# A change to a kernel

A Trainium2 kernel in Tile. Each change is traced through the code before it is run; then its result is given, and at the end why.

## The inputs

From the reference program:

~~~python
D_MODEL = 2048
BATCH = 1
SEQ = 128
DEPTH = 1
DEC_BATCH = 1
DEC_SEQ = 128
PAST_LEN = 128
GRID_W = 64
HEAD_DIM = 128
A_HEADS = 8
A_KV_HEADS = 2
A_GROUP = A_HEADS // A_KV_HEADS
A_WINDOW = 128
BLOCK = 128
B_HEADS = 8
NA_ROWS_MAX = 8
NA_COLS = 16
D_FF = 4 * D_MODEL
ROPE_THETA = 10000.0
EPS = 1e-6
NEG = -1e30
Q_BLOCK = 128
A_Q = A_HEADS * HEAD_DIM
A_KV = A_KV_HEADS * HEAD_DIM
B_QKV = B_HEADS * HEAD_DIM
SPLIT_POINTS = (A_Q, A_Q + A_KV, A_Q + 2 * A_KV, A_Q + 2 * A_KV + B_QKV,
                A_Q + 2 * A_KV + 2 * B_QKV, A_Q + 2 * A_KV + 3 * B_QKV,
                A_Q + 2 * A_KV + 3 * B_QKV + D_MODEL)
IN_WIDTH = A_Q + 2 * A_KV + 3 * B_QKV + 2 * D_MODEL
SCALE = HEAD_DIM ** -0.5
kernel_name = "hybrid_dit_window_gqa_natten_prefix_step"
_drawn_inputs = setup_inputs
def setup_inputs(seed: int = 0) -> dict:
    key = jax.random.key(seed)
    ks = jax.random.split(key, 24)
    f32 = jnp.float32
    def nrm(k, shape, scale):
        return jax.random.normal(k, shape, f32) * scale
    return {
        "x_prompt": nrm(ks[0], (BATCH, SEQ, D_MODEL), 1.0),
        "x_sample": nrm(ks[1], (DEC_BATCH, DEC_SEQ, D_MODEL), 1.0),
        "cache_a_k": nrm(ks[2], (DEC_BATCH, DEPTH, PAST_LEN, A_KV_HEADS, HEAD_DIM), 1.0),
        "cache_a_v": nrm(ks[3], (DEC_BATCH, DEPTH, PAST_LEN, A_KV_HEADS, HEAD_DIM), 1.0),
        "cache_b_k": nrm(ks[4], (DEC_BATCH, DEPTH, PAST_LEN, B_HEADS, HEAD_DIM), 1.0),
        "cache_b_v": nrm(ks[5], (DEC_BATCH, DEPTH, PAST_LEN, B_HEADS, HEAD_DIM), 1.0),
        "c": nrm(ks[6], (DEC_BATCH, D_MODEL), 1.0),
        "c_ctx": nrm(ks[7], (D_MODEL,), 1.0),
        "norm1_w": 1.0 + nrm(ks[8], (DEPTH, D_MODEL), 0.01),
        "norm2_w": 1.0 + nrm(ks[9], (DEPTH, D_MODEL), 0.01),
        "w_ada": nrm(ks[10], (DEPTH, D_MODEL, 6 * D_MODEL), D_MODEL ** -0.5),
        "b_ada": nrm(ks[11], (DEPTH, 6 * D_MODEL), 0.01),
        "w_in": nrm(ks[12], (DEPTH, D_MODEL, IN_WIDTH), D_MODEL ** -0.5),
        "q_norm_a": 1.0 + nrm(ks[13], (DEPTH, HEAD_DIM), 0.01),
        "k_norm_a": 1.0 + nrm(ks[14], (DEPTH, HEAD_DIM), 0.01),
        "q_norm_b": 1.0 + nrm(ks[15], (DEPTH, HEAD_DIM), 0.01),
        "k_norm_b": 1.0 + nrm(ks[16], (DEPTH, HEAD_DIM), 0.01),
        "sink_a": nrm(ks[17], (DEPTH, A_HEADS), 0.5),
        "rpb_b": nrm(ks[18], (DEPTH, B_HEADS, 2 * NA_ROWS_MAX - 1, 2 * NA_COLS - 1), 0.1),
        "w_br_a": nrm(ks[19], (DEPTH, A_Q, D_MODEL), A_Q ** -0.5),
        "w_br_b": nrm(ks[20], (DEPTH, B_QKV, D_MODEL), B_QKV ** -0.5),
        "w_out": nrm(ks[21], (DEPTH, D_MODEL, D_MODEL), D_MODEL ** -0.5),
        "w_up": nrm(ks[22], (DEPTH, D_MODEL, D_FF), D_MODEL ** -0.5),
        "w_down": nrm(ks[23], (DEPTH, D_FF, D_MODEL), D_FF ** -0.5),
    }
def setup_inputs(seed=0):
    import zlib
    import numpy as np
    out = dict(_drawn_inputs(seed))
    spreads = {}
    factors = {'cache_a_k': 2.736,
     'norm1_w': 6.395,
     'norm2_w': 32.191,
     'b_ada': 3.235,
     'q_norm_a': 8.0,
     'k_norm_a': 5.731,
     'q_norm_b': 8.0,
     'k_norm_b': 5.521,
     'sink_a': 8.0,
     'rpb_b': 8.0,
     'cache_a_v': 8.0,
     'cache_b_k': 8.0,
     'cache_b_v': 8.0}
    for name, (base, spread) in spreads.items():
        noise = np.random.default_rng([zlib.crc32(name.encode()), seed]).standard_normal(out[name].shape)
        drawn = base * np.exp(spread * noise) if base else spread * noise
        out[name] = __import__('jax').numpy.asarray(drawn.astype(out[name].dtype))
    for name, factor in factors.items():
        out[name] = (out[name] * factor).astype(out[name].dtype)
    return out
~~~

## The kernel

This version passes the check below.

~~~python
from contextlib import ExitStack
import numpy as np
import concourse.bass as bass
import concourse.tile as tile
from concourse import mybir
from concourse._compat import with_exitstack
from concourse.masks import make_identity
F32 = mybir.dt.float32
F32R = mybir.dt.float32r
BF16 = mybir.dt.bfloat16
AF = mybir.ActivationFunctionType
OP = mybir.AluOpType
AX = mybir.AxisListType
P = 128
D = 2048
KC = D // P
HD = 128
NH = 8
GRID_W = 64
NA_COLS = 16
DFF = 8192
EPS = 1e-6
NEG = -1e30
SCALE = HD ** -0.5
GEN = 48
JOB_GAP = 5
JOB_AT = (0, 1, 3, 6, 8)
POST_AT = {("kvA", 0): -3, ("qA", 0): 0, ("qA", 1): 3, ("kB", 0): 6, ("qB", 0): 9, ("kB", 1): 13, ("qB", 1): 17}
LA = 4
T_AT = (4, 4)
PREP_IN = (4, 6)
LA_OUT = {3: 3, 4: 2, 5: 2, 6: 2, 7: 2, 8: 2}
RL = 4
G1_AT, G1_GAP = 12, 5
SS_AT, SS_GAP = 2, 3.2
PIECES = [[2 * i, 2 * i + 1] for i in range(8)]
G2_GAP = 6
CHUNKS = [2, 2, 2, 2, 4, 4]
ADA_AT = [None, 3, 12, 20, 26, 31, 40, 48]
XS_AT = {1: 6, 2: 16, 3: 34}
COL = {"qA": 0, "kvA": 1024, "qB": 1536, "kB": 2560, "vB": 3584, "gA": 4608, "gB": 6656}
@with_exitstack
def tile_hybrid_step(ctx: ExitStack, tc: tile.TileContext, a):
    nc = tc.nc
    ctx.enter_context(tc.manual_schedule())
    cp = ctx.enter_context(tc.tile_pool(name="consts", bufs=1))
    gp = ctx.enter_context(tc.tile_pool(name="gen", bufs=GEN))
    sp = ctx.enter_context(tc.tile_pool(name="small", bufs=6))
    pacc = ctx.enter_context(tc.tile_pool(name="pacc", bufs=4, space=bass.MemoryType.PSUM))
    paux = ctx.enter_context(tc.tile_pool(name="paux", bufs=4, space=bass.MemoryType.PSUM))
    act, dve, pe, pool, sync = nc.scalar, nc.vector, nc.tensor, nc.gpsimd, nc.sync
    def G(name, dt=F32):
        return gp.tile([P, 1024], dt, name=name, tag="g")
    def SM(n, name):
        return sp.tile([P, 32], F32, name=name, tag="s", bufs=14)[:, :n]
    def bank(name, pool_=None):
        return (pool_ or paux).tile([P, 512], F32, name=name, tag="b")
    def copy(out, in_):
        act.activation(out, in_, AF.Copy)
    def split(hi, lo, full):
        copy(hi, full)
        dve.tensor_tensor(lo, full, hi.bitcast(F32), op=OP.subtract)
    cols = cp.tile([P, 160], F32, name="cols")
    act.dma_start(cols, a["cols"])
    xnT = [G(f"xnT{g}").rearrange("p (k s t) -> p k s t", k=4, s=2) for g in range(4)]
    for g in range(4):
        sync.dma_start(xnT[g].rearrange("p k s t -> p (k s t)"), a["xT"][g])
    baT = cols[:, 32:128].rearrange("p (a k) -> p a k", k=KC)
    nwT = cols[:, 128:160].rearrange("p (a k) -> p a k", k=KC)
    wm = G("wm", BF16)[:, 0:512]
    dve.memset(wm, 0.0)
    def warm(n):
        ps = bank("ps_warm")
        for _ in range(n):
            pe.matmul(ps, wm[:, 0:P], wm, start=True, stop=True)
    onef = cp.tile([P, P], F32, name="onef")
    dve.memset(onef, 1.0)
    pw = cp.tile([P, 64], F32, name="pw")
    pool.memset(pw, -0.5)
    cpad = cp.tile([P, KC, 32], F32, name="cpad")
    pool.memset(cpad, 0.0)
    ident = cp.tile([P, P], F32, name="ident")
    make_identity(nc, ident)
    first = SM(1, "first")
    act.activation(first, pw[:, 0:1], AF.Sigmoid)
    def rsqrt(out, in_, add):
        n = in_.shape[-1]
        t = SM(n, "rs")
        pool.tensor_scalar(t, in_, add, None, op0=OP.add)
        pool.tensor_tensor(out, t, pw[:, :n], op=OP.pow)
    ones = cp.tile([P, P], F32R, name="ones")
    dve.tensor_copy(ones, onef)
    warm(10)
    ps_ss = bank("ps_ss")
    def square_x(g, eng):
        sq = G("sq")
        full = xnT[g].rearrange("p k s t -> p (k s t)")
        for e, c in eng:
            if e == "A":
                act.activation(sq[:, c], full[:, c], AF.Square)
            else:
                dve.tensor_tensor(sq[:, c], full[:, c], full[:, c], op=OP.mult)
        for i in range(8):
            pe.matmul(ps_ss[:, i % 2:i % 2 + 1], sq[:, P * i:P * i + P], onef[:, 0:1], start=g == 0 and i == 0,
                      stop=g == 3 and i == 7)
    lo_, hi_ = slice(0, 512), slice(512, 1024)
    square_x(0, [("A", lo_), ("D", hi_)])
    warm(2)
    sg = SM(32, "sg")
    act.activation(sg, cols[:, 0:32], AF.Sigmoid)
    dve.tensor_tensor(cpad[:, :, 0:2].rearrange("p k s -> p s k"),
                      cols[:, 0:32].rearrange("p (s k) -> p s k", s=2),
                      sg.rearrange("p (s k) -> p s k", s=2), op=OP.mult)
    for g in range(1, 4):
        square_x(g, [("A", lo_), ("D", hi_)])
    r = SM(2, "r")
    dve.tensor_scalar(r, ps_ss[:, 0:2], 1.0 / D, EPS, op0=OP.mult, op1=OP.add)
    pool.tensor_tensor(r, r, pw[:, 0:2], op=OP.pow)
    rD, rB = cp.tile([P, 2, P], F32, name="rD"), cp.tile([P, 256], F32, name="rB")
    ps_r = bank("ps_r")[:, 0:256]
    for s in range(2):
        dve.tensor_scalar(rD[:, s, :], ident, r[:, s:s + 1], None, op0=OP.mult)
    pe.matmul(ps_r, onef, rD.rearrange("p s t -> p (s t)"), start=True, stop=True)
    copy(rB, ps_r)
    def x_scale(g, k0=0, k1=4):
        v = xnT[g][:, k0:k1].rearrange("p k s t -> p k (s t)")
        dve.tensor_tensor(v, v, rB.unsqueeze(1).to_broadcast([P, k1 - k0, 256]), op=OP.mult)
    def wsrc(w, k0, c0):
        return w[k0 // 2, c0 // 512]
    wsteps = []
    cal = {}
    def at(i, fn):
        cal.setdefault(i, []).append(fn)
    pre = {}
    loads = []
    def load_at(i, fn):
        loads.append((i, len(loads), fn))
    def add_step(src, mm, key, half=0):
        st = {"half": half, "mm": mm, "key": key, "i": len(wsteps)}
        wsteps.append(st)
        def load():
            st["raw"] = G("raw")
            sync.dma_start(st["raw"], src)
        load_at(st["i"] - LA, load)
    def add_w(w, k0, c0, mm, key):
        for half in range(2):
            add_step(wsrc(w, k0 + 2 * half, c0), mm, key, half)
    def prep_hi(st):
        st["hi"] = G("wH", F32R)
        copy(st["hi"], st["raw"])
    def prep_lo(st, k):
        if k == 0:
            st["lo"] = G("wL", F32R)
        c = slice(512 * k, 512 * k + 512)
        dve.tensor_tensor(st["lo"][:, c], st["raw"][:, c], st["hi"].bitcast(F32)[:, c], op=OP.subtract)
    def prep(st):
        if "hi" not in st:
            prep_hi(st)
        if "lo" not in st:
            st["lo"] = G("wL", F32R)
            dve.tensor_tensor(st["lo"], st["raw"], st["hi"].bitcast(F32), op=OP.subtract)
        st.pop("raw")
        st["hl"] = tuple(st.pop(n).rearrange("p (k n) -> p k n", k=2) for n in ("hi", "lo"))
    prep_next = [0]
    def prep_to(end):
        while prep_next[0] < min(len(wsteps), end):
            prep(wsteps[prep_next[0]])
            prep_next[0] += 1
    la_at = {}
    def run():
        loads.sort(key=lambda x: x[:2])
        for st in wsteps:
            while loads and loads[0][0] <= st["i"] + RL:
                loads.pop(0)[2]()
            for j in sorted(j for j in pre if j <= st["i"]):
                for fn in pre.pop(j):
                    fn()
            prep_to(st["i"] + la_at.get(st["i"], LA) + 1)
            st["mm"](st)
            st["hl"] = None
            for fn in cal.pop(st["i"], []):
                fn()
    def mm3(acc, stat, st, first, last, order=(0, 1)):
        wh, wl = st["hl"]
        for k in range(2):
            kk = 2 * st["half"] + k
            for tb in order:
                sh, sl = stat(kk, tb)
                f, l = first and k == 0, last and k == 1
                pe.matmul(acc[tb], sh, wh[:, k, :], start=f, stop=False)
                pe.matmul(acc[tb], sh, wl[:, k, :], start=False, stop=False)
                pe.matmul(acc[tb], sl, wh[:, k, :], start=False, stop=l)
    def ada_load(box, part, c0, kq):
        for i in range(2):
            box[kq, i] = G("araw").rearrange("p (k n) -> p k n", k=2)
            sync.dma_start(box[kq, i].rearrange("p k n -> p (k n)"), a["w_gate"][part // 3, 2 * kq + i, c0 // 512])
    def pair_load(box, nsub, fb):
        for q in range(4):
            box[fb, q] = G("araw")
            sync.dma_start(box[fb, q], a["w_pair"][nsub, fb][:, 1024 * q:1024 * q + 1024])
    def pair_mm(box, j, fb):
        if j == 0:
            box["ps"] = bank("ps_ada")
        for q in range(4):
            raw = box.pop((fb, q)).rearrange("p (k n) -> p k n", k=4)
            for k in range(4):
                pe.matmul(box["ps"][32 * k:32 * k + 32, 256 * j:256 * j + 256], cpad[:, 4 * q + k, :], raw[:, k, :],
                          start=j == 0 and q == 0, stop=j == 1 and q == 3, tile_position=(0, 32 * k))
    def ada_evac(box, n=512):
        box["S"] = sp.tile([P, 512], F32, name="S", tag="S", bufs=2)
        copy(box["S"][:, 0:n], box.pop("ps")[:, 0:n])
    mod = {}
    def ada_cols(box, nsub, k0, nk):
        if nsub not in mod:
            mod[nsub] = (cp.tile([P, KC, 2], F32, name=f"shT{nsub}"), cp.tile([P, KC, 2], F32, name=f"scT{nsub}"))
        shT, scT = mod[nsub]
        ps = bank("ps_sel")
        for i in range(2 * nk):
            pe.transpose(ps[:, i * P:(i + 1) * P], box["S"][:, i * P:(i + 1) * P], ident)
        ks = slice(k0, k0 + nk)
        t = SM(4 * nk, "t")
        dve.tensor_reduce(t.rearrange("p (i m) -> p i m", m=2),
                          ps[:, 0:2 * nk * P].rearrange("p (i j m) -> p i m j", j=4, m=32)[:, :, 0:2, :],
                          axis=AX.X, op=OP.add)
        tv = t.rearrange("p (k w s) -> p w k s", w=2, s=2)
        for w, dst in ((1, scT), (0, shT)):
            b = baT[:, 3 * nsub + w, ks].unsqueeze(2).to_broadcast([P, nk, 2])
            dve.tensor_tensor(dst[:, ks, :], tv[:, w], b, op=OP.add)
        dve.scalar_tensor_tensor(scT[:, ks, :], scT[:, ks, :], 1.0,
                                 nwT[:, nsub, ks].unsqueeze(2).to_broadcast([P, nk, 2]), op0=OP.add, op1=OP.mult)
    hH, hL = [None] * 4, [None] * 4
    def make_h(k0, nk):
        shT, scT = mod[0]
        g = k0 // 4
        if k0 % 4 == 0:
            hH[g], hL[g] = (G(f"h{x}{g}", F32R).rearrange("p (k s t) -> p k s t", k=4, s=2) for x in "HL")
        for kk in range(k0, k0 + nk):
            for s in range(2):
                v = xnT[g][:, kk % 4, s, :]
                if s:
                    dve.tensor_scalar(v, v, scT[:, kk, s:s + 1], shT[:, kk, s:s + 1], op0=OP.mult, op1=OP.add)
                else:
                    act.activation(v, v, AF.Identity, scale=scT[:, kk, s:s + 1], bias=shT[:, kk, s:s + 1])
    def split_h(k0, nk):
        g, ks = k0 // 4, slice(k0 % 4, k0 % 4 + nk)
        split(hH[g][:, ks], hL[g][:, ks], xnT[g][:, ks])
    def h_stat(g):
        return lambda kk, tb: (hH[g][:, kk, tb, :], hL[g][:, kk, tb, :])
    w_in = a["w_in"]
    first_units = [("qA", 0), ("qA", 1), ("kvA", 0), ("qB", 0), ("qB", 1), ("kB", 0), ("kB", 1), ("vB", 0), ("vB", 1)]
    late_units = []
    nf = len(first_units)
    units = {}
    def start_steps(u, k0, nk):
        box = {}
        def mm(st, kt):
            if kt == 0:
                box["acc"] = [bank("acc", pacc) for _ in range(2)]
            acc = box["acc"]
            wh, wl = st["hl"]
            last = kt + 2 == nk
            for k in range(2):
                g, kg = divmod(k0 + kt + k, 4)
                for tb in range(2):
                    sh, sl = hH[g][:, kg, tb, :], hL[g][:, kg, tb, :]
                    pe.matmul(acc[tb], sh, wh[:, k, :], start=kt == 0 and k == 0, stop=False)
                    pe.matmul(acc[tb], sh, wl[:, k, :], start=False, stop=False)
                    pe.matmul(acc[tb], sl, wh[:, k, :], start=False, stop=last and k == 1)
            if not last:
                return
            if k0 == 0:
                units[u] = G(f"u_{u[0]}{u[1]}").rearrange("p (s n) -> p s n", s=2)
            for tb in range(2):
                if k0 == 0:
                    copy(units[u][:, tb, :], acc[tb])
                else:
                    dve.tensor_tensor(units[u][:, tb, :], units[u][:, tb, :], acc[tb], op=OP.add)
            box.clear()
        for kt in range(0, nk, 2):
            add_step(wsrc(w_in, k0 + kt, COL[u[0]] + 512 * u[1]), lambda st, kt=kt: mm(st, kt), u)
    def pre_at(i, fn):
        pre.setdefault(i, []).append(fn)
    def mod_pair(f):
        box, k0 = {}, 2 * f
        if f == 0:
            for j in range(2):
                pair_load(box, 0, j)
            for fn in [lambda: pair_mm(box, 0, 0), lambda: pair_mm(box, 1, 1), lambda: x_scale(0, 0, 2),
                       lambda: ada_evac(box), lambda: prep_hi(wsteps[0]), lambda: ada_cols(box, 0, 0, 2),
                       lambda: make_h(0, 2), lambda: prep_lo(wsteps[0], 0), lambda: split_h(0, 2),
                       lambda: prep_lo(wsteps[0], 1), lambda: x_scale(0, 2, 4)]:
                pre_at(0, fn)
            return
        i = ADA_AT[f]
        for j in range(2):
            load_at(i, lambda j=j: pair_load(box, 0, k0 + j))
            at(i, lambda j=j: pair_mm(box, j, k0 + j))
        at(i, lambda: ada_evac(box))
        at(i + 1, lambda: ada_cols(box, 0, k0, 2))
        at(i + 2, lambda: make_h(k0, 2))
        at(i + 3, lambda: split_h(k0, 2))
    for f in range(8):
        mod_pair(f)
    for g, i in XS_AT.items():
        at(i, lambda g=g: x_scale(g))
    k0 = 0
    for nk in CHUNKS:
        for u in first_units:
            start_steps(u, k0, nk)
        k0 += nk
    def unit(w, c0, ktiles, stat, evac, key, order="both"):
        box = {}
        n = len(ktiles)
        for j, k0 in enumerate(ktiles):
            def mm(st, j=j):
                if j == 0 and st["half"] == 0:
                    box["acc"] = [bank("acc", pacc) for _ in range(2)]
                mm3(box["acc"], stat(j), st, j == 0 and st["half"] == 0, j == n - 1 and st["half"] == 1)
                if j == n - 1 and st["half"] == 1:
                    evac(box["acc"])
            add_w(w, k0, c0, mm, key)
    def unit_raw(u):
        def evac(acc):
            units[u] = G(f"u_{u[0]}{u[1]}").rearrange("p (s n) -> p s n", s=2)
            for tb in range(2):
                copy(units[u][:, tb, :], acc[tb])
        return evac
    for u in late_units:
        unit(w_in, COL[u[0]] + 512 * u[1], [0, 4, 8, 12], h_stat, unit_raw(u), u)
    gates = {}
    sig_from = [10 ** 9]
    def unit_gate(u):
        def evac(acc):
            gates[u] = G(f"g_{u[0]}{u[1]}").rearrange("p (s n) -> p s n", s=2)
            for tb in range(2):
                act.activation(gates[u][:, tb, :], acc[tb], AF.Sigmoid if u in direct else AF.Copy)
        return evac
    direct = {("gA", 2), ("gA", 3)}
    for u in [("gB", n) for n in range(4)] + [("gA", n) for n in range(4)]:
        unit(w_in, COL[u[0]] + 512 * u[1], [0, 4, 8, 12], h_stat, unit_gate(u), u)
    def end_of(key):
        return max(st["i"] for st in wsteps if st["key"] == key)
    K2 = {}
    def load_consts():
        K2["rc"] = cp.tile([P, 2, 4, 32], F32, name="rope")
        sync.dma_start(K2["rc"].rearrange("p a b c -> p (a b c)"), a["rope"])
        wb = cp.tile([P, 4, HD], F32, name="wb")
        for n, name in enumerate(("q_norm_a", "k_norm_a", "q_norm_b", "k_norm_b")):
            sync.dma_start(wb[:, n, :], a[name][0].partition_broadcast(P))
        dve.tensor_scalar(wb, wb, float(HD) ** 0.5, None, op0=OP.mult)
        K2["wb"] = {"qA": wb[:, 0, :], "kvA": wb[:, 1, :], "qB": wb[:, 2, :], "kB": wb[:, 3, :]}
        sk = cp.tile([P, 2, NH], F32, name="sink")
        sync.dma_start(sk[:, 0, :], a["sink_a"][0].partition_broadcast(P))
        dve.tensor_scalar(sk[:, 1, :], sk[:, 0, :], -1.0, None, op0=OP.mult)
        K2["sink"], K2["nsink"] = sk[:, 0, :], sk[:, 1, :]
        ca = G("cacheA").rearrange("p (a h d) -> p a h d", a=4, h=2)
        sync.dma_start(ca[:, 0], a["cache_a_kT"])
        sync.dma_start(ca[:, 1], a["cache_a_v"][0, 0])
        kT, cbv = (G(n).rearrange("p (h d) -> p h d", h=NH) for n in ("kTcB", "cbv"))
        sync.dma_start(kT, a["cache_b_kT"])
        sync.dma_start(cbv, a["cache_b_v"][0, 0])
        K2["ca"], K2["kTcA"], K2["kTcB"], K2["cbv"] = ca, ca[:, 0], kT, cbv
    def load_bias():
        bias = G("bias").rearrange("p (h r c) -> p h r c", h=NH, r=2)
        sync.dma_start(bias.rearrange("p h r c -> p (h r c)"), a["rpb_qk"])
        for r in range(2):
            q = slice(r * GRID_W, (r + 1) * GRID_W)
            for r2 in range(2):
                n = GRID_W - NA_COLS
                v = bias[q, :, r2, 0:n]
                pool.affine_select(v, v, [[0, NH], [1, n]], OP.is_ge, NEG, base=NA_COLS // 2, channel_multiplier=-1)
                v = bias[q, :, r2, NA_COLS:]
                pool.affine_select(v, v, [[0, NH], [-1, n]], OP.is_ge, NEG, base=NA_COLS // 2 - 1 - NA_COLS,
                                   channel_multiplier=1)
        K2["bias"] = bias.rearrange("p h r c -> p h (r c)")
    s0 = len([st for st in wsteps if st["key"] in first_units])
    load_at(s0 - nf - 8, load_consts)
    load_at(s0 - nf - 6, load_bias)
    T = {}
    qk = {}
    def qk_stat(u, nh):
        raw = units[u]
        sq = G("sq").rearrange("p (s h d) -> p s h d", s=2, d=HD)[:, :, 0:nh, :]
        for s in range(2):
            act.activation(sq[:, s].rearrange("p h d -> p (h d)"), raw[:, s, 0:nh * HD], AF.Square)
        ssq, r = SM(2 * nh, "ssq"), SM(2 * nh, "rq")
        dve.tensor_reduce(ssq.rearrange("p (s h) -> p s h", s=2), sq, axis=AX.X, op=OP.add)
        rsqrt(r, ssq, HD * EPS)
        qk[u] = sq, r
    def qk_apply(u, nh):
        name, raw = u[0], units[u]
        x4 = raw.rearrange("p s (h d) -> p s h d", d=HD)[:, :, 0:nh, :]
        sq, r = qk.pop(u)
        w = K2["wb"][name]
        for s in range(2):
            for h in range(nh):
                dve.scalar_tensor_tensor(x4[:, s, h, :], x4[:, s, h, :], r[:, s * nh + h:s * nh + h + 1], w,
                                         op0=OP.mult, op1=OP.mult)
        if name in ("qA", "kvA"):
            rc = K2["rc"]
            y = x4[:, 1].rearrange("p h (b c) -> p h b c", c=32)
            t2 = sq[:, 0].rearrange("p h (b c) -> p h b c", c=32)
            for h in range(nh):
                dve.tensor_tensor(t2[:, h, 0::2, :], y[:, h, 1::2, :], rc[:, 1, 0::2, :], op=OP.mult)
                dve.tensor_tensor(t2[:, h, 1::2, :], y[:, h, 0::2, :], rc[:, 1, 1::2, :], op=OP.mult)
            cosb = rc[:, 0].rearrange("p b c -> p (b c)").unsqueeze(1).to_broadcast([P, nh, HD])
            dve.tensor_tensor(x4[:, 1], x4[:, 1], cosb, op=OP.mult)
            dve.tensor_tensor(x4[:, 1], x4[:, 1], sq[:, 0], op=OP.add)
        if name == "kvA":
            pool.dma_start(a["new_a_k"][0, 0].rearrange("t h d -> t (h d)"), raw[:, 0, 0:256])
            pool.dma_start(a["new_a_v"][0, 0].rearrange("t h d -> t (h d)"), raw[:, 0, 256:512])
        if name == "kB":
            pool.dma_start(a["new_b_k"][0, 0, :, 4 * u[1]:4 * u[1] + 4, :].rearrange("t h d -> t (h d)"), raw[:, 0, :])
    def qk_T(u, nh):
        x4 = units[u].rearrange("p s (h d) -> p s h d", d=HD)
        t = G(f"T_{u[0]}{u[1]}").rearrange("p (s h d) -> p s h d", s=2, d=HD)
        for s in range(2):
            ps = bank("ps_qT")
            for h in range(nh):
                pe.transpose(ps[:, h * P:(h + 1) * P], x4[:, s, h, :], ident)
            copy(t[:, s, 0:nh, :].rearrange("p h d -> p (h d)"), ps[:, 0:nh * P])
        T[u] = t
    def v_out(u):
        pool.dma_start(a["new_b_v"][0, 0, :, 4 * u[1]:4 * u[1] + 4, :].rearrange("t h d -> t (h d)"), units[u][:, 0, :])
    e0 = end_of(("vB", 1))
    post_at = {u: e0 + i for u, i in POST_AT.items()}
    for u, i in post_at.items():
        nh = 2 if u[0] == "kvA" else 4
        assert i >= end_of(u)
        at(i, lambda u=u, nh=nh: qk_stat(u, nh))
        at(i + 2, lambda u=u, nh=nh: qk_apply(u, nh))
        at(i + 5, lambda u=u, nh=nh: qk_T(u, nh))
    for n in range(2):
        at(end_of(("vB", n)), lambda n=n: v_out(("vB", n)))
    oH, oL = {}, {}
    def att_job(mix, s, g):
        st = {}
        nb = 1 + s
        nk = P * nb
        def kT(h, b):
            if mix == "A":
                return T["kvA", 0][:, s, g, :] if b == 0 else K2["kTcA"][:, g, :]
            return T["kB", g][:, s, h, :] if b == 0 else K2["kTcB"][:, 4 * g + h, :]
        def v(h, b):
            if mix == "A":
                return units["kvA", 0][:, s, 256 + g * P:256 + (g + 1) * P] if b == 0 else K2["ca"][:, 1, g, :]
            return units["vB", g][:, s, h * P:(h + 1) * P] if b == 0 else K2["cbv"][:, 4 * g + h, :]
        def scores():
            q = T["q" + mix, g]
            st["S"] = []
            for i in range(nb):
                st["S"].append(bank("ps_S"))
            hb = 4 // nb
            for h in range(4):
                for b in range(nb):
                    o = ((h % hb) * nb + b) * P
                    pe.matmul(st["S"][h // hb][:, o:o + P], q[:, s, h, :], kT(h, b), start=True, stop=True)
        def softmax():
            hb = 4 // nb
            prob = st["P"] = G("prob").rearrange("p (h k) -> p h k", h=4)
            mx, nm, den = SM(4, "mx"), SM(4, "nm"), SM(4, "den")
            sv = [x.rearrange("p (h k) -> p h k", h=hb) for x in st["S"]]
            if mix == "B" and s == 1:
                for i in range(nb):
                    hs = slice(i * hb, (i + 1) * hb)
                    dve.scalar_tensor_tensor(prob[:, hs, 0:P], sv[i][:, :, 0:P], SCALE,
                                             K2["bias"][:, 4 * g + i * hb:4 * g + (i + 1) * hb, :], op0=OP.mult, op1=OP.add)
                    act.activation(prob[:, hs, P:2 * P], sv[i][:, :, P:2 * P], AF.Copy, scale=SCALE)
                dve.tensor_reduce(mx, prob[:, :, 0:nk], axis=AX.X, op=OP.max)
                dve.tensor_scalar(nm, mx, -1.0, None, op0=OP.mult)
                for h in range(4):
                    act.activation(prob[:, h, 0:nk], prob[:, h, 0:nk], AF.Exp, bias=nm[:, h:h + 1], accum_out=den[:, h:h + 1])
            else:
                for i in range(nb):
                    dve.tensor_reduce(mx[:, i * hb:(i + 1) * hb], sv[i], axis=AX.X, op=OP.max)
                if mix == "A":
                    dve.scalar_tensor_tensor(nm, mx, -SCALE, K2["nsink"][:, 4 * g:4 * g + 4], op0=OP.mult, op1=OP.min)
                else:
                    dve.tensor_scalar(nm, mx, -SCALE, None, op0=OP.mult)
                for h in range(4):
                    act.activation(prob[:, h, 0:nk], sv[h // hb][:, h % hb, :], AF.Exp, bias=nm[:, h:h + 1], scale=SCALE,
                                   accum_out=den[:, h:h + 1])
            st["den"] = den
            if mix == "A":
                st["es"] = es = SM(4, "es")
                dve.tensor_tensor(es, nm, K2["sink"][:, 4 * g:4 * g + 4], op=OP.add)
                act.activation(es, es, AF.Exp)
        def normalise():
            den, prob = st["den"], st["P"]
            if mix == "A":
                dve.tensor_tensor(den, den, st["es"], op=OP.add)
            rd = SM(4, "rd")
            dve.reciprocal(rd, den)
            for h in range(4):
                dve.tensor_scalar(prob[:, h, 0:nk], prob[:, h, 0:nk], rd[:, h:h + 1], None, op0=OP.mult)
        def probs_T():
            st["PT"] = G("probT").rearrange("p (b h q) -> p b h q", b=2, h=4)
            for b in range(nb):
                ps = bank("ps_PT")
                for h in range(4):
                    pe.transpose(ps[:, h * P:(h + 1) * P], st["P"][:, h, b * P:(b + 1) * P], ident)
                copy(st["PT"][:, b].rearrange("p h q -> p (h q)"), ps)
        def values():
            ps = bank("ps_o")
            if mix == "A":
                for b in range(nb):
                    pe.matmul(ps, v(0, b), st["PT"][:, b].rearrange("p h q -> p (h q)"), start=b == 0, stop=b == nb - 1)
            else:
                for h in range(4):
                    for b in range(nb):
                        pe.matmul(ps[:, h * P:(h + 1) * P], v(h, b), st["PT"][:, b, h, :], start=b == 0, stop=b == nb - 1)
            if (mix, g) not in oH:
                oH[mix, g], oL[mix, g] = (G(f"o{x}{mix}{g}", F32R).rearrange("p (h s q) -> p h s q", h=4, s=2) for x in "HL")
            psv = ps.rearrange("p (h q) -> p h q", h=4)
            copy(oH[mix, g][:, :, s, :], psv)
            dve.tensor_tensor(oL[mix, g][:, :, s, :], psv, oH[mix, g][:, :, s, :].bitcast(F32), op=OP.subtract)
        return scores, softmax, normalise, probs_T, values
    t = 0
    for mix, s, g in [("A", 0, 0), ("A", 1, 0), ("A", 0, 1), ("A", 1, 1), ("B", 0, 0), ("B", 1, 0), ("B", 0, 1), ("B", 1, 1)]:
        need = [post_at["kvA", 0] + 6, post_at["qA", g] + 6] if mix == "A" else [
            post_at["kB", g] + 6, post_at["qB", g] + 6, end_of(("vB", g)) + 1]
        t = max([t + JOB_GAP] + need)
        for i, f in zip(JOB_AT, att_job(mix, s, g)):
            at(t + i, f)
    att_end = t + JOB_AT[-1]
    def sigmoids():
        for u in gates:
            if u not in direct:
                t = gates[u].rearrange("p s n -> p (s n)")
                act.activation(t, t, AF.Sigmoid)
    sig_at = end_of(("gA", 1)) + 2
    assert att_end < sig_at, (att_end, sig_at)
    at(sig_at, sigmoids)
    mH, mL = [None] * 4, [None] * 4
    mt = {}
    def tT(src, hi, lo):
        for s in range(2):
            ps = bank("ps_T")
            for k in range(4):
                pe.transpose(ps[:, k * P:(k + 1) * P], src[:, s, k * P:(k + 1) * P], ident)
            psv = ps.rearrange("p (k t) -> p k t", k=4)
            copy(hi[:, :, s, :], psv)
            dve.tensor_tensor(lo[:, :, s, :], psv, hi[:, :, s, :].bitcast(F32), op=OP.subtract)
    def HL(name):
        return [G(name + x, F32R).rearrange("p (k s t) -> p k s t", k=4, s=2) for x in "HL"]
    def br_unit(n):
        def evac_a(acc):
            for s in range(2):
                dve.tensor_tensor(gates["gA", n][:, s, :], gates["gA", n][:, s, :], acc[s], op=OP.mult)
        def evac_b(acc):
            gb = gates.pop(("gB", n))
            ga = gates.pop(("gA", n))
            for s in range(2):
                dve.tensor_tensor(gb[:, s, :], gb[:, s, :], acc[s], op=OP.mult)
                dve.tensor_tensor(ga[:, s, :], ga[:, s, :], gb[:, s, :], op=OP.add)
            mt[n] = ga
        def stat(mix):
            return lambda j: (lambda kk, tb: (oH[mix, j][:, kk, tb, :], oL[mix, j][:, kk, tb, :]))
        unit(a["w_br_a"], 512 * n, [0, 4], stat("A"), evac_a, ("ya", n))
        unit(a["w_br_b"], 512 * n, [0, 4], stat("B"), evac_b, ("yb", n))
        def trans():
            mH[n], mL[n] = HL(f"m{n}")
            tT(mt.pop(n), mH[n], mL[n])
        at(end_of(("yb", n)) + 2, trans)
    br0 = len(wsteps)
    for n in range(4):
        br_unit(n)
    x1 = {}
    gbc = {}
    xin = [a["x_prompt"][0], a["x_sample"][0]]
    def load_x(n):
        x1[n] = G(f"x1_{n}").rearrange("p (s n) -> p s n", s=2)
        for s in range(2):
            sync.dma_start(x1[n][:, s, :], xin[s][:, n * 512:(n + 1) * 512])
    ssq2 = cp.tile([P, 2, 4], F32, name="ssq2")
    def resid(which, acc, n, s):
        t = sp.tile([P, 512], F32, name="t", tag="S", bufs=2)
        dve.tensor_tensor(t, gbc[which, n][:, s, :], acc, op=OP.mult)
        dve.tensor_tensor(x1[n][:, s, :], x1[n][:, s, :], t, op=OP.add)
    def square_sum(n, s):
        t = sp.tile([P, 512], F32, name="t", tag="S", bufs=2)
        act.activation(t, x1[n][:, s, :], AF.Square, accum_out=ssq2[:, s, n:n + 1])
    def m_stat(j):
        return lambda kk, tb: (mH[j][:, kk, tb, :], mL[j][:, kk, tb, :])
    for n in range(4):
        at(br0 + 8 * n, lambda n=n: load_x(n))
    h2 = {}
    def out_unit(n):
        def evac(acc):
            for s in range(2):
                resid("g1", acc[s], n, s)
                square_sum(n, s)
        unit(a["w_out"], 512 * n, [0, 4, 8, 12], m_stat, evac, ("out", n))
    def split_unit(w, c0, stat, evac_s, key, mid):
        box = {"hl": []}
        tiles = [{} for _ in range(4)]
        def pass_s(s, at_k):
            for j in range(8):
                st = box["hl"][j]
                for k in range(2):
                    kk = 2 * (j % 2) + k
                    sh, sl = stat(j // 2)(kk, s)
                    pe.matmul(box["acc"][s], sh, st[0][:, k, :], start=j == 0 and k == 0, stop=False)
                    pe.matmul(box["acc"][s], sh, st[1][:, k, :], start=False, stop=False)
                    pe.matmul(box["acc"][s], sl, st[0][:, k, :], start=False, stop=j == 7 and k == 1)
                for fn in at_k.get(j, []):
                    fn()
            evac_s(box["acc"][s], s)
        for j in range(4):
            def mm(st, j=j):
                jj = 2 * j + st["half"]
                if jj == 0:
                    box["acc"] = [bank("acc", pacc) for _ in range(2)]
                box["hl"].append(st["hl"])
                stt = st["hl"]
                for k in range(2):
                    kk = 2 * st["half"] + k
                    sh, sl = stat(j)(kk, 0)
                    pe.matmul(box["acc"][0], sh, stt[0][:, k, :], start=jj == 0 and k == 0, stop=False)
                    pe.matmul(box["acc"][0], sh, stt[1][:, k, :], start=False, stop=False)
                    pe.matmul(box["acc"][0], sl, stt[0][:, k, :], start=False, stop=jj == 7 and k == 1)
                for fn in mid.get((0, jj), []):
                    fn()
                if jj == 7:
                    evac_s(box["acc"][0], 0)
                    pass_s(1, {i: mid.get((1, i), []) for i in range(8)})
                    box.clear()
            add_w(w, 4 * j, c0, mm, key)
    for n in range(3):
        out_unit(n)
    h2f, h2H, h2L = {}, {}, {}
    def norm2(s):
        sst, ms, r = SM(1, "ss"), SM(1, "ms"), SM(1, "r")
        dve.tensor_reduce(sst, ssq2[:, s, :], axis=AX.X, op=OP.add)
        dve.tensor_scalar(ms, sst, 1.0 / D, None, op0=OP.mult)
        rsqrt(r, ms, EPS)
        prep_to(end_of(("out", 3)) + 1 + PREP_IN[s])
        for n in range(4):
            if n not in h2f:
                h2f[n] = G(f"h2f{n}").rearrange("p (s n) -> p s n", s=2)
            if n % 2:
                act.activation(h2f[n][:, s, :], x1[n][:, s, :], AF.Copy, scale=r)
            else:
                dve.tensor_scalar(h2f[n][:, s, :], x1[n][:, s, :], r, None, op0=OP.mult)
    def norm2_T(s, g):
        shT, scT = mod[1]
        if g not in h2H:
            h2H[g], h2L[g] = HL(f"h2{g}")
        ps = bank("ps_h2")
        for k in range(4):
            pe.transpose(ps[:, k * P:(k + 1) * P], h2f[g][:, s, k * P:(k + 1) * P], ident)
        full = h2f[g][:, s, :].rearrange("p (k t) -> p k t", k=4)
        for k in range(4):
            kk = 4 * g + k
            if g % 2:
                dve.tensor_scalar(full[:, k, :], ps[:, k * P:(k + 1) * P], scT[:, kk, s:s + 1], shT[:, kk, s:s + 1],
                                  op0=OP.mult, op1=OP.add)
            else:
                act.activation(full[:, k, :], ps[:, k * P:(k + 1) * P], AF.Identity,
                               scale=scT[:, kk, s:s + 1], bias=shT[:, kk, s:s + 1])
    def norm2_split(s, g):
        split(h2H[g][:, :, s, :], h2L[g][:, :, s, :], h2f[g][:, s, :].rearrange("p (k t) -> p k t", k=4))
    def norm2_at(p, s):
        T, S = (lambda g: lambda: norm2_T(s, g)), (lambda g: lambda: norm2_split(s, g))
        j = T_AT[s]
        return {(p, j): [T(0), T(1), S(0)], (p, j + 1): [T(2), T(3), S(1)], (p, j + 2): [S(2), S(3)]}
    def evac_out3(acc, s):
        resid("g1", acc, 3, s)
        square_sum(3, s)
        norm2(s)
    split_unit(a["w_out"], 512 * 3, m_stat, evac_out3, ("out", 3), norm2_at(1, 0))
    aH, aL = {}, {}
    up_r = {}
    def h2_stat(j):
        return lambda kk, tb: (h2H[j][:, kk, tb, :], h2L[j][:, kk, tb, :])
    def up_evac(n, acc, s):
        if n not in up_r:
            up_r[n] = G(f"up{n}").rearrange("p (s n) -> p s n", s=2)
        act.activation(up_r[n][:, s, :], acc, AF.Relu)
        act.activation(up_r[n][:, s, :], up_r[n][:, s, :], AF.Square)
    def up_T(n):
        aH[n], aL[n] = HL(f"a{n}")
        tT(up_r.pop(n), aH[n], aL[n])
    def up_unit(n):
        w, c0 = a["w_up"], 512 * n
        if n == 0:
            split_unit(w, c0, h2_stat, lambda acc, s: up_evac(0, acc, s), ("up", 0), norm2_at(0, 1))
        else:
            unit(w, c0, [0, 4, 8, 12], h2_stat,
                 lambda acc: [up_evac(n, acc[s], s) for s in range(2)], ("up", n))
        at(end_of(("up", n)) + 2, lambda: up_T(n))
    def last_unit(w, c0, ktiles, stat, evac_s, key):
        box = {"hl": {}}
        n = 2 * len(ktiles)
        def mms(q, tb):
            wh, wl = box["hl"][q]
            for k in range(2):
                sh, sl = stat(q // 2)(2 * (q % 2) + k, tb)
                pe.matmul(box["acc"][tb], sh, wh[:, k, :], start=q == 0 and k == 0, stop=False)
                pe.matmul(box["acc"][tb], sh, wl[:, k, :], start=False, stop=False)
                pe.matmul(box["acc"][tb], sl, wh[:, k, :], start=False, stop=q == n - 1 and k == 1)
        for j, k0 in enumerate(ktiles):
            def mm(st, j=j):
                q = 2 * j + st["half"]
                if q == 0:
                    box["acc"] = [bank("acc", pacc) for _ in range(2)]
                box["hl"][q] = st["hl"]
                mms(q, 0)
                if q < n - 2:
                    mms(q, 1)
                if q == n - 1:
                    evac_s(box["acc"], 0)
                    mms(q - 1, 1)
                    mms(q, 1)
                    evac_s(box["acc"], 1)
                    box.clear()
            add_w(w, k0, c0, mm, key)
    dsum = {}
    last = len(PIECES) - 1
    def gate_sum(n):
        d = dsum.pop(n)
        for s in range(2):
            dve.tensor_tensor(d[:, s, :], d[:, s, :], gbc["g2", n][:, s, :], op=OP.mult)
            dve.tensor_tensor(x1[n][:, s, :], x1[n][:, s, :], d[:, s, :], op=OP.add)
    def out_s(acc, n, s):
        resid("g2", acc[s], n, s)
        out = a["y_prompt"] if s == 0 else a["y_sample"]
        sync.dma_start(out[0][:, n * 512:(n + 1) * 512], x1[n][:, s, :])
    def down_unit(p, n):
        def evac(acc):
            if p == 0:
                dsum[n] = G(f"dsum{n}").rearrange("p (s n) -> p s n", s=2)
            for s in range(2):
                if p == last:
                    out_s(acc, n, s)
                elif p == 0:
                    copy(dsum[n][:, s, :], acc[s])
                else:
                    dve.tensor_tensor(dsum[n][:, s, :], dsum[n][:, s, :], acc[s], op=OP.add)
        def stat(j):
            return lambda kk, tb: (aH[PIECES[p][j]][:, kk, tb, :], aL[PIECES[p][j]][:, kk, tb, :])
        if p == last and n == 3:
            last_unit(a["w_down"], 512 * n, [4 * j for j in PIECES[p]], stat, lambda acc, s: out_s(acc, n, s), ("down", p, n))
            return
        unit(a["w_down"], 512 * n, [4 * j for j in PIECES[p]], stat, evac, ("down", p, n))
        if p == last - 1:
            at(end_of(("down", p, n)) + 3, lambda: gate_sum(n))
    for n in PIECES[0]:
        up_unit(n)
    for p in range(len(PIECES)):
        nxt = PIECES[p + 1] if p + 1 < len(PIECES) else []
        for n in nxt[:1]:
            up_unit(n)
        for n in range(4):
            down_unit(p, n)
        for n in nxt[1:]:
            up_unit(n)
    def ex(i, fn):
        extra.setdefault(i, []).append(fn)
    extra = {}
    def spread(h, n):
        hi, lo = G("SH", F32R)[:, 0:512 * n], G("SL", F32R)[:, 0:512 * n]
        split(hi, lo, h)
        return hi, lo
    def gate_bc(which, n, box):
        gbc[which, n] = G(f"{which}_{n}").rearrange("p (s n) -> p s n", s=2)
        for s in range(2):
            ps = bank("ps_g")
            for i, t in enumerate(box["hl"]):
                pe.matmul(ps, ones, t[:, 512 * s:512 * s + 512], start=i == 0, stop=i == 1)
            copy(gbc[which, n][:, s, :], ps)
    def gate_init(box, part, n):
        box["acc"] = G("gacc").rearrange("p (s n) -> p s n", s=2)
        pool.memset(box["acc"], 0.0)
        for s in range(2):
            pool.dma_start(box["acc"][0:1, s, :], a["b_ada"][:, part * D + n * 512:part * D + (n + 1) * 512])
    def gate_dve(box, kq, half):
        raw = box.pop((kq, half))
        for j in range(2):
            for s in range(2):
                dve.scalar_tensor_tensor(box["acc"][:, s, :], raw[:, j, :], cpad[:, 4 * kq + 2 * half + j, s:s + 1],
                                         box["acc"][:, s, :], op0=OP.mult, op1=OP.add)
    def sched_gate(which, part, i0, gap):
        for n in range(4):
            box = {}
            ex(i0 + 4 * n * gap - 2, lambda box=box, n=n: gate_init(box, part, n))
            for kq in range(4):
                i = i0 + (4 * n + kq) * gap
                load_at(i, lambda box=box, n=n, kq=kq: ada_load(box, part, 512 * n, kq))
                ex(i, lambda box=box, kq=kq: gate_dve(box, kq, 0))
                ex(i + gap // 2, lambda box=box, kq=kq: gate_dve(box, kq, 1))
            ex(i + gap // 2, lambda box=box: box.update(hl=spread(box.pop("acc").rearrange("p s n -> p (s n)"), 2)))
            ex(i + gap // 2 + 4, lambda n=n, box=box: gate_bc(which, n, box))
        return i + gap // 2 + 4
    end = sched_gate("g1", 2, s0 + G1_AT, G1_GAP)
    assert end <= br0 + 32, (end, br0)
    for c in range(8):
        box = {}
        for j in range(2):
            i = s0 + SS_AT + int((4 * c + 2 * j) * SS_GAP)
            load_at(i, lambda box=box, c=c, j=j: pair_load(box, 1, 2 * c + j))
            ex(i, lambda box=box, c=c, j=j: pair_mm(box, j, 2 * c + j))
        ex(i, lambda box=box: ada_evac(box))
        ex(i + 1, lambda box=box, c=c: ada_cols(box, 1, 2 * c, 2))
    assert i + 1 <= end_of(("out", 2)), (i, end_of(("out", 2)))
    end = sched_gate("g2", 5, end_of(("up", 2)), G2_GAP)
    assert end <= end_of(("down", len(PIECES) - 2, 3))
    e = end_of(("out", 3))
    for i, v in LA_OUT.items():
        la_at[e + i] = v
    for i, fns in extra.items():
        cal[i] = fns + cal.get(i, [])
    run()
    assert not cal and not pre, (sorted(cal), sorted(pre))
_INS = ["x_prompt", "x_sample", "cache_a_k", "cache_a_v", "cache_b_k", "cache_b_v", "c", "c_ctx", "norm1_w", "norm2_w",
        "w_ada", "b_ada", "w_in", "q_norm_a", "k_norm_a", "q_norm_b", "k_norm_b", "sink_a", "rpb_b", "w_br_a", "w_br_b",
        "w_out", "w_up", "w_down"]
_OUTS = [("y_prompt", (1, 128, 2048)), ("y_sample", (1, 128, 2048)), ("new_a_k", (1, 1, 128, 2, 128)),
         ("new_a_v", (1, 1, 128, 2, 128)), ("new_b_k", (1, 1, 128, 8, 128)), ("new_b_v", (1, 1, 128, 8, 128))]
def _rope_table():
    n = HD // 4
    pos = np.arange(128)
    inv = np.float32(10000.0) ** (-np.arange(n, dtype=np.float32) / np.float32(n))
    out = np.zeros((128, 2, 4, n), np.float32)
    for i, p in enumerate((pos // GRID_W, pos % GRID_W)):
        ang = p.astype(np.float32)[:, None] * inv
        out[:, 0, 2 * i] = out[:, 0, 2 * i + 1] = np.cos(ang)
        out[:, 1, 2 * i], out[:, 1, 2 * i + 1] = -np.sin(ang), np.sin(ang)
    return out.reshape(128, 2 * HD)
def _layout(x):
    def tiles(w, n=512):
        k, m = w.shape
        return w.reshape(k // 256, 2, P, m // n, n).transpose(0, 3, 2, 1, 4).reshape(k // 256, m // n, P, 2 * n)
    out = {n: x[n] for n in ("x_prompt", "x_sample", "b_ada", "q_norm_a", "k_norm_a", "q_norm_b", "k_norm_b", "sink_a",
                             "cache_a_v", "cache_b_v")}
    for n in ("w_in", "w_br_a", "w_br_b", "w_out", "w_up", "w_down"):
        out[n] = tiles(x[n][0])
    out["xT"] = np.stack([x["x_prompt"][0], x["x_sample"][0]]).reshape(2, P, 4, 4, P).transpose(2, 4, 3, 0, 1).reshape(4, P, 1024)
    rows = np.concatenate([x["c_ctx"], x["c"][0], x["b_ada"][0], x["norm1_w"][0], x["norm2_w"][0]])
    out["cols"] = rows.reshape(160, P).T
    ada = x["w_ada"][0]
    out["w_gate"] = np.stack([tiles(ada[:, p * D:(p + 1) * D]) for p in (2, 5)])
    pairs = []
    for p in (0, 3):
        w = ada[:, p * D:(p + 2) * D].reshape(KC, P, 2, KC, P)
        pairs.append(w.transpose(3, 1, 0, 2, 4).reshape(KC, P, KC * 2 * P))
    out["w_pair"] = np.stack(pairs)
    out["cache_a_kT"] = x["cache_a_k"][0, 0].transpose(2, 1, 0)
    out["cache_b_kT"] = x["cache_b_k"][0, 0].transpose(2, 1, 0)
    q, k = np.arange(P)[:, None], np.arange(P)[None, :]
    rpb = x["rpb_b"][0]
    dr = k // GRID_W - q // GRID_W + rpb.shape[1] // 2
    dc = np.clip(k % GRID_W - q % GRID_W + rpb.shape[2] // 2, 0, rpb.shape[2] - 1)
    out["rpb_qk"] = rpb[:, dr, dc].transpose(1, 0, 2).reshape(P, NH * P)
    return {n: np.ascontiguousarray(v) for n, v in out.items()}
def kernel(**inputs):
    import concourse.bacc as bacc
    from concourse.bass_utils import run_bass_kernel_spmd
    nc = bacc.Bacc("TRN2", target_bir_lowering=False, num_devices=1)
    arrays, aps = {}, {}
    given = _layout({n: np.asarray(inputs[n]) for n in _INS})
    given["rope"] = _rope_table()
    for n, v in given.items():
        arrays[f"in_{n}"] = v
        aps[n] = nc.dram_tensor(f"in_{n}", v.shape, mybir.dt.from_np(v.dtype), kind="ExternalInput").ap()
    for n, shape in _OUTS:
        aps[n] = nc.dram_tensor(f"out_{n}", shape, F32, kind="ExternalOutput").ap()
    with tile.TileContext(nc) as tc:
        tile_hybrid_step(tc, aps)
    r = run_bass_kernel_spmd(nc, [arrays], core_ids=[0])
    return tuple(r.results[0][f"out_{n}"] for n, _ in _OUTS)
~~~

## The check

Each version is built for the chip and then run in the instruction-level simulator with its race detector on. The run must end, and the outputs must be finite and agree with the reference within bounds. A version can fail by a data race, a semaphore race, a deadlock, NaN or inf, wrong values, a read of memory that it has not written, or a refusal by the build. The simulator fills memory that was never written with NaN and refuses most reads of bytes that still belong to an earlier tile. Tile gives a tile its slot at its first write; tiles of one tag take their slots in the order in which the code first writes them, while other ready work may be reordered; a deadlock over slots is found when the kernel is built. The race detector takes semaphore waits and drains, with what follows from them, as order. Queue order serves between TensorE's matmuls and transposes, except in the row-tile case below; on another engine it does not order a compute instruction's write after an earlier compute instruction's read, whatever the distance. It also counts as data races, when nothing orders them, two engines on one PSUM bank and 32-partition quadrant, reads included; two matmuls from different row tiles of one tiling mode into one bank and quadrant; and two Pool instructions in which different Q7 cores both read or both write the same 16 partitions, the cores being counted from each operand's start partition. A wait on an engine's compute instruction covers its earlier compute instructions. Most reads of SBUF or PSUM bytes last written under another tensor's name are refused, padding included.

## Change 1, to the kernel above

~~~diff
--- before.py
+++ after.py
@@ -32,7 +32,8 @@
 LA_OUT = {3: 3, 4: 2, 5: 2, 6: 2, 7: 2, 8: 2}
 RL = 4
 G1_AT, G1_GAP = 12, 5
-SS_AT, SS_GAP = 2, 3.2
+SS_AT, SS_GAP = 2, 6.4
+FB_DVE, DOT_AT, DOT_GAP = 8, 84, 6
 PIECES = [[2 * i, 2 * i + 1] for i in range(8)]
 G2_GAP = 6
 CHUNKS = [2, 2, 2, 2, 4, 4]
@@ -211,8 +212,6 @@
         copy(box["S"][:, 0:n], box.pop("ps")[:, 0:n])
     mod = {}
     def ada_cols(box, nsub, k0, nk):
-        if nsub not in mod:
-            mod[nsub] = (cp.tile([P, KC, 2], F32, name=f"shT{nsub}"), cp.tile([P, KC, 2], F32, name=f"scT{nsub}"))
         shT, scT = mod[nsub]
         ps = bank("ps_sel")
         for i in range(2 * nk):
@@ -228,6 +227,8 @@
             dve.tensor_tensor(dst[:, ks, :], tv[:, w], b, op=OP.add)
         dve.scalar_tensor_tensor(scT[:, ks, :], scT[:, ks, :], 1.0,
                                  nwT[:, nsub, ks].unsqueeze(2).to_broadcast([P, nk, 2]), op0=OP.add, op1=OP.mult)
+    for n in range(2):
+        mod[n] = (cp.tile([P, KC, 2], F32, name=f"shT{n}"), cp.tile([P, KC, 2], F32, name=f"scT{n}"))
     hH, hL = [None] * 4, [None] * 4
     def make_h(k0, nk):
         shT, scT = mod[0]
@@ -794,7 +795,43 @@
         return i + gap // 2 + 4
     end = sched_gate("g1", 2, s0 + G1_AT, G1_GAP)
     assert end <= br0 + 32, (end, br0)
-    for c in range(8):
+    cB = {}
+    def load_cond():
+        for s in range(2):
+            for h in range(2):
+                cB[s, h] = G(f"cB{s}{h}")
+                sync.dma_start(cB[s, h], a["crow"][s:s + 1, 1024 * h:1024 * h + 1024].partition_broadcast(P))
+    def silu_cond(s, h):
+        t = G("sgB")
+        act.activation(t, cB[s, h], AF.Sigmoid)
+        dve.tensor_tensor(cB[s, h], cB[s, h], t, op=OP.mult)
+    def dot_load(box, fb, w):
+        for h in range(2):
+            box[w, h] = G("aT")
+            sync.dma_start(box[w, h], a["w_adaT"][w, fb - FB_DVE, h])
+    def dot(box, fb, w, s):
+        dst = mod[1][w][:, fb, s:s + 1]
+        for h in range(2):
+            raw = box[w, h]
+            out = raw if s else G("junk")
+            dve.tensor_tensor_reduce(out, raw, cB[s, h], 1.0, dst if h else baT[:, 3 + w, fb:fb + 1], OP.mult, OP.add, dst)
+    def dot_end():
+        scT = mod[1][1][:, FB_DVE:KC, :]
+        nw = nwT[:, 1, FB_DVE:KC].unsqueeze(2).to_broadcast([P, KC - FB_DVE, 2])
+        dve.scalar_tensor_tensor(scT, scT, 1.0, nw, op0=OP.add, op1=OP.mult)
+    load_at(DOT_AT - 8, load_cond)
+    for q in range(4):
+        ex(DOT_AT - 5 + q, lambda q=q: silu_cond(*divmod(q, 2)))
+    for n, fb in enumerate(range(FB_DVE, KC)):
+        box = {}
+        for w in range(2):
+            i = DOT_AT + (2 * n + w) * DOT_GAP
+            load_at(i, lambda box=box, fb=fb, w=w: dot_load(box, fb, w))
+            for s in range(2):
+                ex(i + s * DOT_GAP // 2, lambda box=box, fb=fb, w=w, s=s: dot(box, fb, w, s))
+    ex(i + DOT_GAP, dot_end)
+    assert i + DOT_GAP <= end_of(("out", 2)), (i, end_of(("out", 2)))
+    for c in range(FB_DVE // 2):
         box = {}
         for j in range(2):
             i = s0 + SS_AT + int((4 * c + 2 * j) * SS_GAP)
@@ -845,6 +882,9 @@
         w = ada[:, p * D:(p + 2) * D].reshape(KC, P, 2, KC, P)
         pairs.append(w.transpose(3, 1, 0, 2, 4).reshape(KC, P, KC * 2 * P))
     out["w_pair"] = np.stack(pairs)
+    f0 = FB_DVE * P
+    out["w_adaT"] = np.stack([ada[:, p * D + f0:(p + 1) * D].reshape(2, 1024, KC - FB_DVE, P).transpose(2, 0, 3, 1) for p in (3, 4)])
+    out["crow"] = np.stack([x["c_ctx"], x["c"][0]])
     out["cache_a_kT"] = x["cache_a_k"][0, 0].transpose(2, 1, 0)
     out["cache_b_kT"] = x["cache_b_k"][0, 0].transpose(2, 1, 0)
     q, k = np.arange(P)[:, None], np.arange(P)[None, :]
~~~

### Trace

1. The hunks, in order.
 - Constants: `SS_GAP` goes from 3.2 to 6.4, and `FB_DVE, DOT_AT, DOT_GAP = 8, 84, 6` is new.
 - `ada_cols` no longer creates the `mod` tiles. Four `[P, 16, 2]` tiles are created earlier from `cp`, under the same names.
 - New code adds `cB` (4 tiles of tag "g"), `sgB`, `aT` (2 per dot unit) and `junk`. Dots on DVE write columns 8..15 of `mod[1]`, and `dot_end` finishes the scale.
 - The pair loop for nsub 1 now runs `c` over 0..3.
 - `_layout` adds `w_adaT` and `crow`.

2. The `mod` move. Both tiles of a pair existed before under names `shT0`, `scT0`, `shT1`, `scT1`, so the `cp` bytes are unchanged. `mod[1]` must exist before `dot` reads `mod[1][w]`, and the loop sits at function level before `run()`. The loop variable `n` is captured by no earlier deferred lambda, since those bind `n=n` or take it as a parameter. This closes.

3. Layout of `w_adaT`. `ada[:, p*D+1024:(p+1)*D]` is [2048, 1024]. Reshaped it is (2, 1024, 8, 128), and transposed by (2,0,3,1) it is (8, 2, 128, 1024): block, k-half, feature, k. `a["w_adaT"][w, fb - 8, h]` is therefore [128, 1024], matching `G("aT")`. Stacking p = 3, 4 gives w=0 shift and w=1 scale, as `mod[1] = (shT, scT)` and `baT[:, 3 + w]` expect. Feature is the partition, which is the `cols` layout.

4. Values. `crow` has row 0 = `c_ctx` and row 1 = `c`, the order used in `cols`. `silu_cond` forms c·sigmoid(c) once per (s, h), at steps 79..82, through `divmod(q, 2)`. The dot with h=0 starts from the bias and writes `dst`; with h=1 it starts from `dst` and adds the other half. `dot_end` then computes (sc+1)·nw on blocks 8..15, while `ada_cols` does so only on its own `ks`, blocks 0..7. No block is scaled twice or missed.

5. Does the in-place `out = raw` destroy weights still needed? s=0 runs at i into `junk`; s=1 runs at i+3 and overwrites each half as its last use. Output and input have the same pattern, so no shifted overlap arises. Tile tracks the write after read and the read of `dst`.

6. Operands. All inputs are F32 in SBUF and start at partition 0, so no quadrant mismatch arises between `raw`, `cB` and the pointer scalar. `scalar` is `[P,1]` F32, and the accumulator output goes to SBUF. The positional argument order of `tensor_tensor_reduce` fits (scale, initial, op0, op1, accumulator). The Trainium skill does not give that signature, so this rests on the visible shape of the call. The `crow` load broadcasts a `[1, 1024]` slice, where the older loads broadcast a 1-D row; whether the leading 1 is absorbed is not shown in the printed lines.

7. Step numbers. First units: 9 × 8 = 72 steps, so s0=72. Gates take 72..135, br0=136, br runs to 167, out 0..2 end at 175, 183, 191. The last dot unit starts at 84+15·6=174 and `dot_end` is at 180 ≤ 191. The last pair is at 74+int(14·6.4)=163, and 164 ≤ 191. g1 ends at 165 ≤ 168. `norm2_T` reads `mod[1]` only after out 3's first pass, at 199, so every column is written first.

8. Conditioning loads: key 76 is taken at step 72, and the sigmoid runs at 79..82, before the first dot at 84. `aT` for 84 is loaded at step 80. All keys are integers inside the run, so `assert not cal` holds.

9. Slots of tag "g": 48. Added are `cB` 4 tiles (72..177) and `aT` 2 to 4, while pair tiles are live half as often. Can an allocation wait for a release that itself needs a later allocation? Weights hold 4 raw and 8 hi/lo tiles between steps, with 15 at the peak of `prep`.

10. Step 86: h 8, caches and bias 4, units 5, T 4, prob 1, o 2, gates 1, gacc 1, araw 3, cB 4, aT 2, pair 4, weights 12, which is 51 in code order. Raw and aT loads make 54, and prep 56. The PE needs no new "g" slot for mm 86..89 (8 released), for `pair_mm` at 86 (4) or for `probs_T` at 88 (prob, 1). That leaves 43, so it proceeds.

11. Step 108, the tightest. Entering: h 8, caches/bias 3, units 2, T 2, prob 1, o 6, gates 4, gacc 1, gbc 1, araw 2, cB 4, aT 2, weights 12, total 48. Loads add raw 1 and pair 4; hi and lo bring it to 55. The PE can run mm 108, 109, 110 and the transposes of job B10 at 108; values at 110 need the new probT, so the PE stops there. Released: 6+1=7, which leaves exactly 48. Raw 112 is then released, and one `junk` fits at a time. Next `probT` fits, its copies let values run, and mm 111 and `pair_mm` at 112 release more before prob B01. No cycle.

12. Step 110: 52 entering, 59 with loads and prep. Released ahead: mm 110..113 (8), PT and vB0 (2), pair (4), leaving 45. Around 134: 56 at most, with mm 134 and later releasing weights and the eight h tiles after 135. Around 150: 52, with no PE blocker near. The margin is thin but present.

13. PSUM "b" banks in `paux`: `ps_ada` is held from j=0 to j=1, now about 13 steps (99 to 112). At 112 the holders are `ps_ada`, `ps_o` and two score banks, that is 4 of 4, with evacuations needing no new bank. The dots use no PSUM, and no new engine pair meets on a bank.

14. Weighing. Arithmetic, layout, asserts and write-before-read all close. The riskiest new accesses are the added "g" tiles at step 108, closed by the PE matmuls whose hi/lo tiles are already prepared (`prep_to(st["i"] + la_at.get(st["i"], LA) + 1)`). The broadcast shape stays a lesser doubt at build, and a slot deadlock is the likeliest failure otherwise. The forecast is that the version passes.

Verdict before the run: it passes the check (chance of passing: 68 in 100).

### Result

The version deadlocked.

~~~text
DeadlockException: Deadlock detected!
Tile ps_S_2779 (needed by I-2784, InstMatmult from kernel.py::458) is waiting for a slot of tag 'b' of pool 'paux' (bufs=4); all of that tag's slots are held by ps_S_2778, ps_ada_2454, ps_qT_2758, ps_qT_2764.
Tile sgB_2754 (needed by I-2755, InstActivation from kernel.py::806) is waiting for a slot of tag 'g' of pool 'gen' (bufs=48); all of that tag's slots are held by T_kvA0_2409, T_qA0_2516, T_qA1_2634, aT_2662, aT_2664, araw_2658, araw_2660, araw_2726, araw_2728, araw_2730, araw_2732, bias_1919, cB00_2365, cB01_2367, cB10_2369, cB11_2371, cacheA_1870, cbv_1874, g_gB0_2628, gacc_2750, hH0_274, hH1_748, hH2_1209, hH3_1624, hL0_275, hL1_749, hL2_1210, hL3_1625, kTcB_1873, prob_2597, raw_2610, raw_2656, raw_2703, raw_2724, u_kB1_503, u_kvA0_362, u_qB0_385, u_qB1_443, u_vB0_529, u_vB1_568, wH_2612, w [cut]
If the tiles on a line above must be live at the same time, raise bufs= for their tag or give some of them another tag.
  line 908, in kernel: with tile.TileContext(nc) as tc:
~~~

## Trying a fix

At step 82, `sgB_2754` waits with 48 "g" slots held: four `cB`, two `aT`, six `araw`, `gacc_2750` and the rest; the cut part likely holds the other weight tiles. `T_kB0` comes after it, so `ps_qT_2758` and `ps_qT_2764` cannot be copied out. With `ps_S_2778` and `ps_ada_2454` they fill `paux`; `ps_S_2779` stops the PE before mm 83 frees weights. `SS_GAP` 6.4 holds `ps_ada` from 74 to 86 instead of 80; `DOT_AT` 84 puts the dot tiles inside attention. Removing `sgB` alone would leave `T_kB0` without a slot. A repair must restore both margins: the old pair cadence, and dots after attention. With `DOT_AT` 140, `cB` is loaded at 128 and `aT` from 136, after the h tiles' last use. Gap 3 puts `dot_end` at 188, within 191.

~~~diff
--- before.py
+++ after.py
@@ -33,6 +33,6 @@
 RL = 4
 G1_AT, G1_GAP = 12, 5
-SS_AT, SS_GAP = 2, 6.4
-FB_DVE, DOT_AT, DOT_GAP = 8, 84, 6
+SS_AT, SS_GAP = 2, 3.2
+FB_DVE, DOT_AT, DOT_GAP = 8, 140, 3
 PIECES = [[2 * i, 2 * i + 1] for i in range(8)]
 G2_GAP = 6
~~~

Up to step 127 the tiles and their order match the passing kernel. From 128 to 135 about 47 "g" tiles are wanted, preparation included. Near 145 and 165 code order reaches about 52, but the PE can run four prepared steps ahead and free eight. Pairs end at 118, so no `ps_ada` meets the later transposes. Left are the unrun values of `tensor_tensor_reduce` and its `dst` used as both initial and result; a pass is likely. Chance of passing: 82 in 100.

The patched version passed the check.

The run confirms that the patch cures the slot cycle for the check; the patched version was not run on a chip. "A repair must restore both margins" is too strong: with slots free at 82, `T_kB0` drains the banks. `SS_GAP` 3.2, not tested alone, gives up the wider pair spacing; `DOT_AT` 140, the dots' overlap with attention. "Up to step 127" should read 120: from 121 the passing kernel loads a fifth pair.

## Why change 1 failed

Before the change, the closed `ps_ada` left a bank at step 82 and seven tiles fewer were wanted in tag "g": four `cB`, two `aT` and the `sgB` that waits. That link through `T_kB0` is read from the code.

On a chip. The build stops while the instructions are being ordered, so no program exists and nothing reaches a chip.

The trace in hindsight. Steps 9 to 13 went wrong together. Step 9 asked the right question, but its list of added tiles has only `cB` and `aT` and leaves out `junk` and `sgB`. Steps 10 to 12 tested only 86, 108, 110 and, briefly, 134 and 150, and step 11 called 108 the tightest. Step 82, where `gate_init`, the last `sgB`, `qk_T` of kB0 and the second job's scores coincide, was never visited, though step 8 had placed the sigmoids at 79..82.

Step 10 says "The PE needs no new "g" slot for mm 86..89". That assumes that PE had already got past 82.

Step 13 says "evacuations needing no new bank". That is true of banks, but the evacuation of `ps_qT` needs a new "g" slot, for `t = G(f"T_{u[0]}{u[1]}")`. Step 13 also took only the `ps_ada` span 99 to 112 and left out the first, 74 to 86.

`POST_AT` (kB0 at 77, so `qk_T` at 82), `JOB_GAP` 5 (jobs at 77 and 82) and `paux` with `bufs=4`, together with the `ps_ada` that `SS_GAP` 6.4 keeps open, show five banks wanted at 82. Five banks do no harm while a "g" slot is free for the copies, so banks and slots had to be counted together. Step 14 did name a slot deadlock as the likeliest failure, but closed it at step 108.

To carry over. When a change adds tiles to a shared tag or lengthens the life of a PSUM bank, list every bank wanted at each step where transposes and scores meet, and check whether emptying a bank needs a new slot of a crowded tag, its own or one behind another tile in code order.
